# A change to a kernel

A Trainium2 kernel in raw Bass. Each change is traced through the code before it is run; then its result is given, and at the end why.

## The inputs

From the reference program:

~~~python
D_MODEL = 1024
BATCH = 1
SEQ = 256
DEPTH = 2
GRID_W = 64
CTX_LEN = 256
D_MIX = D_MODEL
GROUP_W = D_MIX // 4
GLA_HEADS = 4
GLA_DV = GROUP_W // GLA_HEADS
GLA_DK = GLA_DV // 2
GLA_QK_W = GLA_HEADS * GLA_DK
GLA_GATE_RANK = 16
GLA_GATE_NORM = 16.0
GLA_CHUNK = 64
CONF_WIDTH = 31
SC_WIDTH = 3
POOL_WINDOWS = (2, 4, 8, 16)
POOL_GROUPS = 4
POOL_GW = GROUP_W // POOL_GROUPS
N_GROUPS = 4
EXPERTS_PER_GROUP = 8
N_EXPERTS = N_GROUPS * EXPERTS_PER_GROUP
TOP_K_INNER = 2
D_EXPERT = D_MODEL // 2
MOE_BLOCK = 256
NORM_EPS = 1e-6
IN_SPLITS = (GLA_QK_W, GLA_QK_W, GROUP_W, GROUP_W, GLA_GATE_RANK, GLA_GATE_RANK,
             2 * GROUP_W, GROUP_W, GROUP_W, GROUP_W, GROUP_W)
N_IN = 2 * GLA_QK_W + 2 * GLA_GATE_RANK + 8 * GROUP_W
kernel_name = 'hybrid_parallel_group_flow_block'
_drawn_inputs = setup_inputs
def setup_inputs(seed: int = 0) -> dict:
    key = jax.random.key(seed)
    keys = iter(jax.random.split(key, 32))
    def rnd(shape, scale):
        return jax.random.normal(next(keys), shape, jnp.float32) * scale
    L, D = DEPTH, D_MODEL
    return {
        'x': rnd((BATCH, SEQ, D), 1.0),
        'c': rnd((BATCH, D), 1.0),
        'ctx': rnd((BATCH, CTX_LEN, D), 1.0),
        'c_ctx': rnd((D,), 1.0),
        'w_mod': rnd((L, D, 6 * D), 0.5 * D ** -0.5),
        'b_mod': rnd((L, 6 * D), 0.02),
        'g_norm1': 1.0 + rnd((L, D), 0.05),
        'g_norm2': 1.0 + rnd((L, D), 0.05),
        'w_in': rnd((L, D, N_IN), D ** -0.5),
        'gla_w_gate_f': rnd((L, GLA_GATE_RANK, GLA_QK_W), GLA_GATE_RANK ** -0.5),
        'gla_b_gate_f': rnd((L, GLA_QK_W), 0.1),
        'gla_w_gate_b': rnd((L, GLA_GATE_RANK, GLA_QK_W), GLA_GATE_RANK ** -0.5),
        'gla_b_gate_b': rnd((L, GLA_QK_W), 0.1),
        'gla_g_out': 1.0 + rnd((L, GROUP_W), 0.05),
        'conf_w_dw': rnd((L, CONF_WIDTH, GROUP_W), CONF_WIDTH ** -0.5),
        'conf_b_dw': rnd((L, GROUP_W), 0.02),
        'conf_ln_g': 1.0 + rnd((L, GROUP_W), 0.05),
        'conf_ln_b': rnd((L, GROUP_W), 0.02),
        'sc_w_dw': rnd((L, SC_WIDTH, GROUP_W), SC_WIDTH ** -0.5),
        'pool_w': rnd((L, POOL_GROUPS, POOL_GW, POOL_GW), POOL_GW ** -0.5),
        'pool_scale': 1.0 + rnd((L, GROUP_W), 0.1),
        'w_out': rnd((L, D_MIX, D), D_MIX ** -0.5),
        'router_w_group': rnd((L, D, N_GROUPS), D ** -0.5),
        'router_b_group': rnd((L, N_GROUPS), 0.01),
        'router_w_expert': rnd((L, D, N_EXPERTS), D ** -0.5),
        'router_b_expert': rnd((L, N_EXPERTS), 0.01),
        'expert_w_in': rnd((L, N_EXPERTS, D, 2 * D_EXPERT), D ** -0.5),
        'expert_w_out': rnd((L, N_EXPERTS, D_EXPERT, D), D_EXPERT ** -0.5),
        'g_final': 1.0 + rnd((D,), 0.05),
    }
def setup_inputs(seed=0):
    import zlib
    import numpy as np
    out = dict(_drawn_inputs(seed))
    spreads = {}
    factors = {'c_ctx': 2.983,
     'gla_w_gate_f': 2.752,
     'gla_b_gate_f': 5.475,
     'gla_w_gate_b': 3.403,
     'gla_b_gate_b': 8.0,
     'gla_g_out': 5.184,
     'conf_b_dw': 5.134,
     'conf_ln_g': 5.796,
     'conf_ln_b': 21.34,
     'router_b_group': 14.404,
     'router_b_expert': 21.91,
     'pool_scale': 3.177}
    for name, (base, spread) in spreads.items():
        noise = np.random.default_rng([zlib.crc32(name.encode()), seed]).standard_normal(out[name].shape)
        drawn = base * np.exp(spread * noise) if base else spread * noise
        out[name] = jnp.asarray(drawn.astype(out[name].dtype))
    for name, factor in factors.items():
        out[name] = (out[name] * factor).astype(out[name].dtype)
    return out
~~~

## The kernel

This version passes the check below. Parts that the changes do not touch are left out, as marked.

~~~python
import numpy as np
from contextlib import ExitStack
import concourse.bass as bass
from concourse import mybir
ALU = mybir.AluOpType
ACT = mybir.ActivationFunctionType
F32 = mybir.dt.float32
BF16 = mybir.dt.bfloat16
I32 = mybir.dt.int32
U32 = mybir.dt.uint32
AX_X = mybir.AxisListType.X
P = 128
D = 1024
KT = D // P
DEPTH = 2
SEQ = 256
CTX = 256
XT_TILES = SEQ // P
TILES = (SEQ + CTX) // P
GRID_W = 64
ROWS = SEQ // GRID_W
# ... lines 22 to 34 left out
NG = 4
# ... lines 36 to 41 left out
QTR = D // 4
# ... lines 43 to 50 left out
WIN = [(C_CONF, C_SC), (C_SC, C_XP), (C_XP, N_IN), (C_Q, C_G), (C_G, C_CONF)]
PADW = 8
# ... lines 53 to 65 stand in the diff
        return np.concatenate([rows[:, :, :, u:v].reshape(DEPTH, -1) for u, v in WIN], axis=1)
    if name == "w_out":
# ... lines 68 to 75 left out
    at = 0
# ... lines 77 to 88 left out
def constants():
# ... lines 90 to 118 left out
    key = np.tile(np.arange(P, dtype=np.float32)[:, None], (1, DEPTH))
# ... lines 120 to 122 left out
        for n, (e, at) in enumerate(FIXED[l].items()):
# ... lines 124 to 138 left out
    put("inv", inv.reshape(P, -1))
    return c
# ... lines 141 to 161 stand in the diff
            steps += [("next", 0), ("next", 1)]
    return steps + [("out", last, 0), ("out", last, 1), ("rms", last)]
def turned_jobs(name, i):
    return [((name, i, 0), "D"), ((name, i, 1), "D")]
def half_jobs(half):
    return [(("norm", 1, half, j), "AD"[j % 2]) for j in range(KT // 2)]
def scan_jobs(l, opened):
    readers = {"mod": "A", "next": "A", "o": "AD", "ty": "A", "out": "D", "pre": "D"}
    jobs = []
# ... lines 171 to 181 stand in the diff
        elif name != "pre" and not (name == "out" and opened):
            jobs.append(((name, *args), readers[name]))
    return jobs
def psum_jobs(l, opened=False):
    nt = layer_tiles(l)
    jobs = []
# ... lines 188 to 202 left out
    jobs += [(("var",), "A")]
# ... lines 204 to 211 stand in the diff
    jobs += [(("router",), "A")] * opened + [(("next", 2), "A")] * more + half_jobs(1) + [(("router",), "A")] * (not opened)
# ... lines 213 to 219 left out
class PsumJobs:
    def __init__(self, jobs):
        self.keys = [k for k, _ in jobs]
        self.readers = [c for _, c in jobs]
        self.at = {k: i for i, k in enumerate(self.keys)}
# ... lines 225 to 231 left out
        self.last = {}
        self.where = {}
        self.next = 0
    def lay_out(self, order):
        held = {b: -1 for b in range(8)}
        for key in order:
            i = self.at[key]
            b = BANK_OF.get(key[1:], min(held, key=held.get))
            self.where[key], self.last[key] = b, held[b]
# ... lines 241 to 266 stand in the diff
WRITTEN_OUT = 9
# ... lines 268 to 276 left out
def build(nc, t_in, out):
    ctx = ExitStack()
    with ctx:
        def sb(name, shape, dt=F32):
            return ctx.enter_context(nc.sbuf_tensor(name, shape, dt))
        def sem(name):
            return ctx.enter_context(nc.semaphore(name))
        SLOT = 4 * D
        ring = sb("ring", [P, 6 * SLOT])
        X = sb("resid", [P, TILES, D])
        gates = sb("gates", [P, 2, D])
        actT = sb("actT", [P, KT * TILES * P])
        work = sb("work", [P, 6144])
        states = sb("states", [P, SLOT])
        held = sb("held", [P, SLOT])
# ... lines 292 to 302 left out
        gnorm = sb("gnorm", [P, KT])
        bmod = sb("bmod", [P, 6, KT])
        first_bg = sb("first_bias_gain", [P, DEPTH, 3, KT])
        modv = sb("modv", [P, 2, 2, 2, KT])
        msb = sb("msb", [P, 1024])
        egate = sb("egate", [P, 2, QTR])
# ... lines 309 to 315 stand in the diff
        xtab = sb("xtab", [1, 3 * PLACES + 2], I32)
        xrow = egate[0:1, 1, 0:5 * PLACES + 2]
        gidx = sb("gidx", [P, 2], U32)
        banks = ctx.enter_context(nc.psum_tensor("bank", [P, 8, 512], F32))
# ... lines 320 to 328 left out
        def bc(ap, axis, n):
            v = ap.unsqueeze(axis)
            shape = list(v.shape)
            shape[axis] = n
            return v.broadcast_to(shape)
# ... lines 334 to 340 stand in the diff
                return [parts, cst[:, TAIL:TAIL + TAIL_N].rearrange("p (k n) -> p k n", k=2)]
# ... lines 342 to 346 left out
        aT = actT[:, :].rearrange("p (k t) -> p k t", k=KT)
# ... lines 348 to 352 left out
        sg, scb, scc, scp, glu, u, sca = [conv[:, 1024 * i:1024 * (i + 1)].rearrange("p (m t) -> p m t", m=2)
# ... lines 354 to 360 left out
        S = states[:, :].rearrange("p (i c n) -> p i c n", i=2, c=NCH)
# ... lines 362 to 375 left out
        class Small:
# ... lines 377 to 383 stand in the diff
        rstd = sm(TILES)
        sso = sm(TILES * HEADS)
# ... lines 386 to 392 stand in the diff
        pos = sm(2 * TILES).rearrange("p (j t) -> p j t", j=2)
# ... lines 394 to 411 left out
        inblk = work[:, 3584:4096].rearrange("p (n b) -> p n b", b=MAX_BLOCKS)
# ... lines 413 to 419 stand in the diff
        s_in = [sem("x_loaded"), sem("ctx_loaded")]
# ... lines 421 to 429 left out
        s_dve, s_act, s_pool = sem("vector_step"), sem("scalar_step"), sem("pool_step")
# ... lines 431 to 442 left out
        s_yc = sem("conf_rows_ready")
# ... lines 444 to 450 left out
        s_pre = sem("last_local_projection_made")
# ... lines 452 to 467 left out
        b_gath = [[sem(f"b_gathered{l}_{b}") for b in range(2)] for l in range(DEPTH)]
        s_xg = sem("s_first_blocks_on_chip")
# ... lines 470 to 476 stand in the diff
        s_gf = sem("final_gain_loaded")
        s_fin = sem("final_rows")
        s_out = sem("stored")
        jobs = PsumJobs([j for l in range(DEPTH) for j in psum_jobs(l)])
        jobs.lay_out([k for l in range(DEPTH) for k, _ in psum_jobs(l, opened=True)])
# ... lines 482 to 499 left out
        def got(eng, who, l, *key):
            eng.wait_ge(read_a if who == "A" else read_d, jobs.upto[jobs.at[(l,) + key]][who])
# ... lines 502 to 508 left out
        def summed(l, n):
            return sum(len(b) for b in BY_ROWS[:l]) + BY_ROWS[l].index(n) + 1
# ... lines 511 to 513 left out
        wout = t_in["w_out"]
# ... lines 515 to 519 left out
        def slot_view(key):
            s, _ = chunks.where[key]
# ... lines 522 to 632 left out
                done(dve.tensor_copy(xtab[0:1, 0:3 * PLACES + 1], bank[0:1, 0:3 * PLACES + 1]), "D", l, "lists")
# ... lines 634 to 636 left out
                done(dve.tensor_copy(xrow[0:1, 0:3 * PLACES + 2], bank[0:1, 0:3 * PLACES + 2]), "D", l, "lists")
# ... lines 638 to 707 left out
        def _(sp):
            sp.dma_start(craw[:, 0, :], t_in["c"][0].rearrange("(p k) -> p k", k=KT)).then_inc(s_c, 16)
            sp.dma_start(craw[:, 1, :], t_in["c_ctx"].rearrange("(p k) -> p k", k=KT)).then_inc(s_c, 16)
            sp.dma_start(X[:, 0:XT_TILES, :], t_in["x"][0].rearrange("(t p) d -> p t d", p=P)).then_inc(s_in[0], 16)
            sp.dma_start(X[:, XT_TILES:, :], t_in["ctx"][0].rearrange("(t p) d -> p t d", p=P)).then_inc(s_in[1], 16)
            for l in range(DEPTH):
                def half_chunk(s, h):
# ... lines 715 to 720 left out
                    sp.dma_start(halves(s)[h], src).then_inc(slot_ready[s], 16)
                for local, key in enumerate(stream(l)):
                    s, _ = chunks.where[key]
                    n = key[2]
                    if local >= (2 if l else 6):
                        sp.wait_ge(slot_ready[chunks.where[stream(l)[local - 2]][0]],
# ... lines 727 to 732 stand in the diff
                                sp.wait_ge(s_byrow, summed(l, freed_by[2]))
# ... lines 734 to 754 left out
                    sp.dma_start(dst, src).then_inc(slot_ready[s], 16)
                    if key == ((l, "win", 3) if l else (0, "wout", 0)):
                        if l:
                            sp.wait_ge(made, jobs.at[(l, "vec")] + 1)
                        else:
                            sp.wait_ge(s_byrow, summed(0, 7))
                        e, c = [k for k, v in HELD[l].items() if v == 9][0]
                        held_src = ewin[e + NE * l:e + NE * l + 1, c, :, :].rearrange("o p n -> (o p) n")
                        sp.dma_start(held[:, :], held_src).then_inc(slot_ready[9], 16)
# ... lines 764 to 769 stand in the diff
                def expert_chunk(e, c, s):
# ... lines 771 to 776 left out
                    sp.dma_start(dst, src).then_inc(slot_ready[s], 16)
# ... lines 778 to 781 left out
                for e, c in ahead:
                    s = expert_slot(e, c)
# ... lines 784 to 789 stand in the diff
                        sp.wait_ge(made, jobs.at[(l, "o", LAYER_T[l] - 1)] + 1)
                    elif s == 8:
                        sp.wait_ge(made, jobs.at[(l, "htok", LAYER_T[l] - 1, 1)] + 1)
                    elif s == 6:
                        sp.wait_ge(s_hd, 16 * sum(LAYER_T[:l + 1]))
# ... lines 795 to 799 left out
                    if l + 1 == DEPTH and s == 8:
                        sp.wait_ge(s_res, sum(LAYER_T))
# ... lines 802 to 822 left out
                else:
# ... lines 824 to 828 left out
                    sp.dma_start(gfin, t_in["g_final"].rearrange("(o d) -> o d", o=1).broadcast_to([P, D])).then_inc(s_gf, 16)
# ... lines 830 to 832 left out
            sp.wait_ge(s_out, 16 * XT_TILES)
        @block.gpsimd
        def _(pool):
            steps = [0]
            def link(ins):
                steps[0] += 1
                ins.then_inc(s_pool, 1)
                pool.wait_ge(s_pool, steps[0])
# ... lines 841 to 844 left out
            for l in range(DEPTH):
                nt = LAYER_T[l]
                vs = 2 if l < DEPTH - 1 else 1
                def store_gates(i):
                    g = i // 5
                    pool.wait_ge(s_gvec, 2 * l + g + 1)
# ... lines 851 to 865 stand in the diff
                    pool.wait_ge(s_gs, 16 * (2 * l + 2))
                    row = 4 * l + 2
                    for g in range(4):
                        pool.dma_start(egate[BLK * g:BLK * (g + 1), 0:vs, :],
                                       bc(gd[row:row + vs, QTR * g:QTR * (g + 1)], 0, BLK)).then_inc(s_eg5, 16)
# ... lines 871 to 874 left out
                if l == 0:
                    s, landed = chunks.where[(0, "mod", 1)]
                    pool.wait_ge(slot_ready[s], landed)
# ... lines 878 to 884 stand in the diff
                    a, b, src = pA, pB, pin[:, m, :]
# ... lines 886 to 945 left out
                for b in range(2):
                    pool.wait_ge(s_xg, 2 * l + b + 1)
                    stage(b, b)
                    if b == 0:
                        if l + 1 < DEPTH:
                            pool.wait_ge(made, jobs.at[(l, "nextT", 1, 1)] + 1)
                        pool.memset(ye[1], 0.0).then_inc(b_ye[l], 1)
                pool.wait_ge(s_tab, l + 1)
                pool.wait_ge(s_hd, 16 * sum(LAYER_T[:l + 1]))
# ... lines 955 to 957 left out
                count = blocks_in_all(pool)
# ... lines 959 to 967 left out
                if l + 1 < DEPTH:
# ... lines 969 to 975 stand in the diff
            def link(ins):
                steps[0] += 1
                ins.then_inc(s_act, 1)
                act.wait_ge(s_act, steps[0])
            def copy(o, i, func=ACT.Copy, **kw):
                return act.activation(o, i, func, **kw)
            act.dma_start(cst[:, 0:INV], t_in["consts"][:, 0:INV]).then_inc(s_cst, 16)
            for l in range(DEPTH):
                r = 3 * KT * l
                act.dma_start(bg_rows[r:r + 2 * KT, :],
                              t_in["b_mod"][l, 0:2 * D].rearrange("(r p) -> r p", p=P)).then_inc(s_bg, 16)
                act.dma_start(bg_rows[r + 2 * KT:r + 3 * KT, :],
                              t_in["g_norm1"][l].rearrange("(r p) -> r p", p=P)).then_inc(s_bg, 16)
            act.wait_ge(s_setup, 1)
            act.wait_ge(s_c, 32)
            for v in range(2):
                act.activation(csil[:, :, v], craw[:, v, :], ACT.Silu).then_inc(s_csil, 1)
# ... lines 993 to 995 left out
            def mod_rows(l, n):
                bank = take(act, l, "mod", n)
                rows = msb[:, :].rearrange("p (k q) -> p k q", k=KT)[:, :, 64 * (n % 2):64 * (n % 2 + 1)]
                done(copy(rows, bank[:, :].rearrange("p (q k) -> p k q", k=KT)), "A", l, "mod", n)
            def quarter_rows(l, q, name):
                half = slice(512 * (q % 2), 512 * (q % 2 + 1))
                done(copy(msb[:, half], take(act, l, name, q)), "A", l, name, q)
            def root_of_squares(l, n, t):
                if n == 1:
                    act.wait_ge(s_res, sum(LAYER_T[:l]) + t + 1)
                elif l and t < LAYER_T[l - 1]:
                    act.wait_ge(s_comb, sum(LAYER_T[:l - 1]) + t + 1)
# ... lines 1008 to 1010 left out
                copy(rstd[:, t:t + 1], ss[:, t:t + 1], ACT.Sqrt, bias=const("eps"), scale=1.0 / D).then_inc(s_ss, 1)
            def norm(l, tiles):
                for t in range(tiles):
                    if l == 0 and t % XT_TILES == 0:
                        act.wait_ge(s_in[t // XT_TILES], 16)
                    root_of_squares(l, 0, t)
            def second_norm(l, t):
# ... lines 1018 to 1023 stand in the diff
                    for v in range(2):
# ... lines 1025 to 1039 left out
            for l in range(DEPTH):
# ... lines 1041 to 1047 left out
                if l == 0:
# ... lines 1049 to 1051 left out
                    for q in range(4):
# ... lines 1053 to 1056 left out
                        for v in range(2):
                            part = aT[:, 2 * q, 256 * v:256 * v + 256]
# ... lines 1059 to 1064 stand in the diff
                for m in range(2):
                    bank = take(act, l, "cgate", m)
                    done(copy(sg[:, m, 0:N], bank[:, 0:N], ACT.Sigmoid), "A", l, "cgate", m)
                for m in range(2):
                    bank = take(act, l, "scb", m)
                    done(copy(scb[:, m, 0:N], bank[:, 0:N]), "A", l, "scb", m)
# ... lines 1071 to 1079 stand in the diff
                    ins = copy(pin[:, m, 0:POOL_X].rearrange("p (r w) -> p r w", r=ROWS)[:, :, PADW:PADW + GRID_W],
# ... lines 1081 to 1084 left out
                bank = take(act, l, "z")
# ... lines 1086 to 1091 stand in the diff
                    ins = copy(o, bank[:, :].rearrange("p (t d c) -> p t d c", t=2, d=2), ACT.Abs)
                    done(ins, "A", l, "zw", i)
# ... lines 1094 to 1096 left out
                copy(flat, flat, ACT.Ln, bias=1.0).then_inc(s_lab, 1)
                got(act, "D", l, "mean")
                copy(sg[:, :, 0:N], glu[:, :, 0:N], ACT.Square).then_inc(s_sq, 1)
# ... lines 1100 to 1113 left out
                for t in range(TILES):
# ... lines 1115 to 1121 stand in the diff
                    if t == 0:
                        act.wait_ge(s_un, l + 1)
                        for m in range(2):
                            copy(glu[:, m, 0:N], glu[:, m, 0:N], ACT.Silu, bias=chv[:, m, V_LB:V_LB + 1],
                                 scale=chv[:, m, V_LG:V_LG + 1]).then_inc(s_yc, 1)
# ... lines 1127 to 1131 left out
                def rows_T(t):
# ... lines 1133 to 1135 left out
                def squares(t):
                    bank = take(act, l, "o", t)
                    sq = ex[:, t % 2, 0:2, :].rearrange("p t c -> p (t c)")
                    if t >= 2:
                        act.wait_ge(s_y, sum(LAYER_T[:l]) + t - 1)
                    done(copy(sq, bank[:, 0:256], ACT.Square), "A", l, "o", t)
# ... lines 1142 to 1149 stand in the diff
                        stages[k[0]](k[1])
# ... lines 1151 to 1154 left out
                for g in range(2):
                    rows = slice(64 * g, 64 * g + NE + NG)
# ... lines 1157 to 1168 left out
                copy(r4[1][:, 0:nt, :], r4[0][:, 0:nt, :], ACT.Exp).then_inc(s_eg, 1)
                act.wait_ge(s_ddh, 2 * l + 2)
                copy(rr[3][:, 0:nt], rr[2][:, 0:nt], ACT.Exp).then_inc(s_eg, 1)
# ... lines 1172 to 1174 left out
                for b in range(2):
                    bank = take(act, l, "first", b)
                    copy(xg[:, b, :], bank[:, 0:QTR]).then_inc(s_xg, 1)
                act.wait_ge(s_xt, l + 1)
                count = blocks_in_all(act)
# ... lines 1180 to 1189 left out
        def _(pe):
            mm = pe.matmul
            tr = pe.transpose
            freed = {"A": 0, "D": 0}
            def clear(l, *key):
                p = jobs.last[(l,) + key]
                if p >= 0:
                    for c in jobs.readers[p]:
                        if jobs.upto[p][c] > freed[c]:
                            freed[c] = jobs.upto[p][c]
                            pe.wait_ge(read_a if c == "A" else read_d, freed[c])
                return PS[jobs.where[(l,) + key]]
# ... lines 1202 to 1206 left out
            def chunk(l, *key):
                s, v = chunks.where[(l,) + key]
                pe.wait_ge(slot_ready[s], v)
                return slot_view((l,) + key)
# ... lines 1211 to 1215 left out
            def mod_product(l, n, name="mod"):
                w = chunk(l + (name == "next"), "mod", n)
                bank = open_(l, name, n)
                for k in range(KT):
                    g = 32 * (k % 4)
                    ins = mm(bank[g:g + 32, :], csil[:, k, :], w[:, k, :], start=k < 4, stop=k >= 4)
                ins.then_inc(made, 1)
            def mod_T(l, i, name="mod"):
                got(pe, "A", l, name, 2 * i + 1)
                for h in range(2):
                    bank = open_(l, name + "T", i, h)
                    for k in range(4):
                        ins = tr(bank[:, k * P:(k + 1) * P], msb[:, (4 * h + k) * P:(4 * h + k + 1) * P], ident)
                    ins.then_inc(made, 1)
# ... lines 1230 to 1267 left out
            for l in range(DEPTH):
# ... lines 1269 to 1277 left out
                if l == 0:
                    def turned(t, k):
# ... lines 1280 to 1395 left out
                for t in range(TILES):
# ... lines 1397 to 1405 left out
                    for m in range(2):
                        bank = open_(l, "pm", m)
                        rows = pin[:, m, 0:POOL_X].rearrange("p (r w) -> p r w", r=ROWS)[:, :, PADW:PADW + GRID_W]
                        ins = mm(bank[:, 0:SEQ], poolw[:, m, :], rows, start=True, stop=True)
                        if nt == TILES:
# ... lines 1411 to 1420 stand in the diff
                        bank = open_(l, name, d)
# ... lines 1422 to 1434 left out
                def rows_T(t):
# ... lines 1436 to 1440 left out
                def scores(t):
# ... lines 1442 to 1450 left out
                def outputs(t):
# ... lines 1452 to 1460 left out
                    for h in range(HEADS):
                        ins = mm(bank[:, DV * h:DV * (h + 1)], scm[:, 0, h * P:(h + 1) * P],
# ... lines 1463 to 1489 stand in the diff
                    if name in stages:
# ... lines 1491 to 1650 left out
                count = blocks_in_all(pe)
# ... lines 1652 to 1663 left out
        def _(dve):
            steps = [0]
# ... lines 1666 to 1669 left out
            def link(ins):
                dve.wait_ge(s_dve, step(ins))
            tt = dve.tensor_tensor
            ts = dve.tensor_scalar
            stt = dve.scalar_tensor_tensor
# ... lines 1675 to 1683 left out
            def quarter(l, q, at, *key):
                half = mt[:, :, 4 * (q % 2):4 * (q % 2) + 4]
                rows = take(dve, at, *key)[:, :].rearrange("p (j g c) -> p c j g", j=4, g=4)[:, 0:2, :, :]
# ... lines 1687 to 1692 left out
                ks = slice(2 * q, 2 * q + 2)
                link(tt(modv[:, 0, :, :, ks], half.rearrange("p v (i k) -> p i v k", i=2),
                        bc(first_bg[:, l, 0:2, ks], 2, 2), ALU.add))
# ... lines 1696 to 1719 stand in the diff
                        bank = take(dve, l, "modT", i, h)
                        rows = bank[:, :].rearrange("p (k g c) -> p c k g", k=4, g=4)[:, 0:2, :, :]
                        done(dve.tensor_reduce(mt[:, :, 4 * h:4 * h + 4], rows, AX_X, ALU.add), "D", l, "modT", i, h)
                    got(dve, "D", l, "modT", i, 1)
                b = bc(bmod[:, i, :], 1, 2)
                if i in (2, 5):
                    tt(gvec[:, i // 5, :, :], sums, b, ALU.add).then_inc(s_gvec, 1)
                    dve.wait_ge(s_gvec, 2 * l + i // 5 + 1)
# ... lines 1728 to 1735 stand in the diff
                    bank = take(dve, l, "norm", 0, k)
# ... lines 1737 to 1752 left out
            def taps(dst, src, m, row, width, both, bias):
                c = width // 2
                def part(kind):
# ... lines 1756 to 1777 left out
            def run_chains(chains):
                last = [0] * len(chains)
# ... lines 1780 to 1789 left out
                dve.wait_ge(s_dve, steps[0])
            for l in range(DEPTH):
# ... lines 1792 to 1804 left out
                if l == 0:
                    def plain(k):
                        done(dve.tensor_copy(aT[:, k, :], take(dve, 0, "norm", 0, k)), "D", 0, "norm", 0, k)
                    for k in (1, 3, 5):
                        plain(k)
                    for q in range(4):
                        quarter(0, q, 0, "modT", q)
                        for v in range(2):
                            k = 2 * q + 1
                            part = aT[:, k, 256 * v:256 * v + 256]
                            ins = ts(part, part, modv[:, 0, 1, v, k:k + 1], modv[:, 0, 0, v, k:k + 1], ALU.mult, ALU.add)
# ... lines 1816 to 1821 stand in the diff
                for m in range(2):
# ... lines 1823 to 1831 left out
                for m in range(2):
# ... lines 1833 to 1838 stand in the diff
                    ins = tt(scp[:, m, 0:N], bank[:, 0:N], scc[:, m, 0:N], ALU.mult)
# ... lines 1840 to 1885 left out
                for m in range(2):
                    bank = take(dve, l, "pm", m)
                    done(ts(u[:, m, 0:N], bank[:, 0:N], chv[:, m, V_PS:V_PS + 1], None, ALU.mult),
                         "D", l, "pm", m)
# ... lines 1890 to 1895 stand in the diff
                    q = qkvg[:, :, 0:QK_W]
                    k = qkvg[:, :, QK_W:2 * QK_W]
                    qt = TILES if nt == TILES else nt
# ... lines 1899 to 1905 stand in the diff
                    for par in range(2):
# ... lines 1907 to 1925 left out
                for n in range(1, NCH):
                    for d in range(2):
                        c, p = ORDER[d][n], ORDER[d][n - 1]
# ... lines 1929 to 1934 stand in the diff
                        masked(t + 1)
# ... lines 1936 to 1949 left out
                def residual(t, h):
# ... lines 1951 to 1960 left out
                        ins.then_inc(s_res, 1)
# ... lines 1962 to 1968 stand in the diff
                        stages[name](*args)
# ... lines 1970 to 1975 left out
                def turn(k):
# ... lines 1977 to 1997 left out
                count = blocks_in_all(dve)
# ... lines 1999 to 2001 left out
                for t in range(nt):
# ... lines 2003 to 2005 left out
                    part = banks[:, a:a + 4, QTR * (t % XT_TILES):QTR * (t % XT_TILES + 1)]
# ... lines 2007 to 2035 left out
~~~

## The check

Each version is built for the chip and then run in the instruction-level simulator with its race detector on. The run must end, and the outputs must be finite and agree with the reference within bounds. A version can fail by a data race, a semaphore race, a deadlock, NaN or inf, wrong values, a read of memory that it has not written, or a refusal by the build. The simulator fills memory that was never written with NaN and refuses most reads of bytes that still belong to an earlier tile. The race detector takes semaphore waits and drains, with what follows from them, as order. Queue order serves between TensorE's matmuls and transposes, except in the row-tile case below; on another engine it does not order a compute instruction's write after an earlier compute instruction's read, whatever the distance. It also counts as data races, when nothing orders them, two engines on one PSUM bank and 32-partition quadrant, reads included; two matmuls from different row tiles of one tiling mode into one bank and quadrant; and two Pool instructions in which different Q7 cores both read or both write the same 16 partitions, the cores being counted from each operand's start partition. A wait on an engine's compute instruction covers its earlier compute instructions. Most reads of SBUF or PSUM bytes last written under another tensor's name are refused, padding included.

## Change 1, to the kernel above

~~~diff
--- before.py
+++ after.py
@@ -53,13 +53,16 @@
 PX = GRID_W + 2 * PADW
 POOL_X = ROWS * PX
 POOL_N = POOL_X + CTX + 2 * PADW
-BY_ROWS = [(4, 7, 5, 6), (4, 5, 6, 7)]
+BY_ROWS = [(10, 11, 4, 7, 5, 6), (4, 5, 6, 7, 8, 9, 10, 11)]
 def in_chunks(name, a):
     if name == "w_mod":
         first = a[:, :, 0:2 * D].reshape(DEPTH, P, KT, 2, 4, 256).transpose(0, 4, 1, 2, 3, 5)
         rest = a[:, :, 2 * D:].reshape(DEPTH, P, KT, 8, 512).transpose(0, 3, 1, 2, 4)
         rest = rest.reshape(DEPTH, 8, P, -1)
-        rest[:, 0:4] = a[:, :, 2 * D:4 * D].reshape(DEPTH, D, 2, P, 2, 4).transpose(0, 2, 4, 3, 5, 1).reshape(DEPTH, 4, P, -1)
+        turned = a[:, :, 2 * D:].reshape(DEPTH, D, 4, P, 2, 4).transpose(0, 2, 4, 3, 5, 1).reshape(DEPTH, 8, P, -1)
+        for l in range(DEPTH):
+            for n in BY_ROWS[l]:
+                rest[l, n - 4] = turned[l, n - 4]
         return np.concatenate([first.reshape(DEPTH, 4, P, -1), rest], axis=1)
     if name == "w_in":
         rows = a.reshape(DEPTH, KT, P, N_IN).transpose(0, 2, 1, 3)
@@ -141,21 +144,23 @@
 def gla_steps(l):
     nt = layer_tiles(l)
     last = nt - 1
-    steps = [("scores", 0), ("scores", 1), ("pre", 0, 0), ("pre", 0, 1), ("o", 0), ("mod", 10), ("mod", 11)]
+    if nt == XT_TILES:
+        return [("scores", 0), ("scores", 1), ("pre", 0, 1), ("pre", 1, 0), ("o", 0), ("pre", 1, 1), ("o", 1),
+                ("sum", 5), ("ty", 0), ("out", 0, 0), ("out", 0, 1), ("rms", 0), ("ty", 1), ("out", 1, 0), ("out", 1, 1),
+                ("turn", 0), ("modu", 0), ("rms", 1)]
+    steps = [("scores", 0), ("scores", 1), ("pre", 0, 0), ("pre", 0, 1), ("o", 0)]
     for t in range(1, nt):
         if t + 1 < nt:
             steps.append(("scores", t + 1))
         steps.append(("o", t))
         if t == 1:
-            steps.append(("modT", 5))
+            steps.append(("sum", 5))
         if t == 3:
             steps.append(("nextT", 0))
         steps += [("ty", t - 1), ("pre", t, 0)]
         outs = [("out", t - 1, 0), ("out", t - 1, 1)]
         if t < last:
             steps += [("pre", t, 1)] + outs
-        elif nt == XT_TILES:
-            steps += outs + [("rms", 0), ("ty", t), ("pre", t, 1), ("turn", 0), ("modu", 0)]
         else:
             steps += [("rms", 0), ("rms", 1), ("ty", t), ("pre", t, 1), ("turn", 0), ("modu", 0)] + outs + [("rms", 2)]
         if t == 2:
@@ -171,11 +176,11 @@
     for name, *args in gla_steps(l):
         if name == "scores":
             jobs += [(("score", args[0], 0), "D"), (("score", args[0], 1), "D")]
-        elif name in ("modT", "nextT"):
+        elif name == "nextT":
             jobs += turned_jobs(name, args[0])
         elif name == "turn":
             jobs += half_jobs(args[0])
-        elif name in ("rms", "modu"):
+        elif name in ("rms", "modu", "sum"):
             continue
         elif name == "pre" and opened:
             jobs.append((("out", *args), "D"))
@@ -204,8 +209,11 @@
     jobs += [(("cum", i), "A") for i in range(4)] + [(("dec",), "A")]
     jobs += [(("qkv", 0), "A"), (("pm", 0), "D"), (("pm", 1), "D"), (("qkv", 1), "A")]
     jobs += [(("qkv", 2), "A"), (("qkv", 3), "A")]
-    jobs += [(("mod", 8), "A"), (("mod", 9), "A")]
-    jobs += [(("tq", 0), "A"), (("tk", 0), "A")] + turned_jobs("modT", 4) + [(("tq", 1), "A"), (("tk", 1), "A")]
+    if l == 0:
+        jobs += [(("mod", 8), "A"), (("mod", 9), "A")]
+    else:
+        jobs += [(("out", 0, 0), "D")] * opened
+    jobs += [(("tq", 0), "A"), (("tk", 0), "A")] + turned_jobs("modT", 4) * (l == 0) + [(("tq", 1), "A"), (("tk", 1), "A")]
     jobs += [(("kv", t, par), "D") for t in (2, 3, 0, 1) for par in range(2)]
     jobs += scan_jobs(l, opened)
     more = l + 1 < DEPTH
@@ -241,26 +249,26 @@
             held[b] = i
 class Ring:
     def __init__(self):
-        self.count = [0] * 12
+        self.count = [0] * 13
         self.where = {}
     def add(self, key, slot):
-        self.count[slot] += 32 if slot >= 10 else 16
+        self.count[slot] += 32 if slot in (10, 11) else 16
         self.where[key] = (slot, self.count[slot])
 def stream(l):
     keys = [(l, "win", n) for n in (0, 1, 2, 4, 3)]
     if l == 0:
-        keys = [(0, "mod", 0)] + keys[0:1] + [(0, "mod", n) for n in (1, 2, 3)] + keys[1:]
-        keys += [(0, "mod", n) for n in (7, 4, 5, 6)] + [(0, "wout", 0), (0, "mod", 9), (0, "mod", 8)]
+        keys = [(0, "mod", 0)] + keys[0:1] + [(0, "mod", n) for n in (1, 2, 10, 3, 11)] + keys[1:]
+        keys += [(0, "mod", n) for n in (7, 4, 5, 6)] + [(0, "wout", 0), (0, "mod", 9), (0, "mod", 8), (0, "wout", 1)]
     else:
         keys += [(l, "mod", n) for n in (4, 5, 6, 7)] + [(l, "wout", 0), (l, "mod", 8), (l, "mod", 9)]
-    keys += [(l, "wout", 1), (l, "mod", 10), (l, "mod", 11)]
+        keys += [(l, "wout", 1), (l, "mod", 10), (l, "mod", 11)]
     if l + 1 < DEPTH:
         keys += [(l + 1, "mod", n) for n in range(4)]
     return keys
 def stream_slots(l):
-    slots = [3, 0, 2, 1, 3, 1, 2, 3, 0] if l == 0 else [0, 1, 2, 3, 0]
+    slots = [3, 0, 2, 1, 9, 3, 12, 1, 2, 3, 0] if l == 0 else [0, 1, 2, 3, 0]
     slots += ([9, 1, 2, 1, 3, 2, 1] if l == 0 else [1, 2, 1, 3, 2, 1, 3])
-    return slots + ([1, 0, 2] + [0, 2, 0, 2] if l + 1 < DEPTH else [1, 0, 3])
+    return slots + ([1] + [0, 2, 0, 2] if l + 1 < DEPTH else [1, 3, 0])
 GROUPS = [(0, 1, 2), (3, 4, 5), (8, 6, 7)]
 HELD = [{(NE - 1, 0): 9}, {(3, 0): 9, (3, 1): 10, (3, 2): 11}]
 ALWAYS = 4
@@ -309,7 +317,7 @@
         gvec = sb("gvec", [P, 2, 2, KT])
         csil = sb("csil", [P, KT, 32])
         craw = sb("craw", [P, 2, KT])
-        small = sb("small", [P, 240])
+        small = sb("small", [P, 256])
         gtab = sb("gtab", [P, MAX_BLOCKS + 4], I32)
         tabt = sb("tabt", [P, MAX_BLOCKS])
         tabw = sb("tabw", [P, MAX_BLOCKS])
@@ -334,7 +342,7 @@
         ident = const("ident")
         ones = const("ones")
         slot = [ring[:, s * SLOT:(s + 1) * SLOT] for s in range(6)] + [states[:, :], work[:, 6144 - SLOT:], actT[:, :],
-                                                                 held[:, :]]
+                                                                 held[:, :], None, None, work[:, 0:SLOT]]
         def halves(s):
             parts = arena[:, 0:2 * D].rearrange("p (k n) -> p k n", k=2)
             if s == 11:
@@ -377,7 +385,7 @@
             at = 0
             def __call__(self, n):
                 self.at += n
-                assert self.at <= 240
+                assert self.at <= 256
                 return small[:, self.at - n:self.at]
         sm = Small()
         ss = sm(TILES)
@@ -386,7 +394,7 @@
         ro = sm(TILES * HEADS)
         warm = sm(1)
         dec = sm(2 * NCH).rearrange("p (i c) -> p i c", i=2)
-        mt, mt3 = [sm(2 * KT).rearrange("p (v k) -> p v k", v=2) for _ in range(2)]
+        mt, mt3, mt5 = [sm(2 * KT).rearrange("p (v k) -> p v k", v=2) for _ in range(3)]
         r4 = [sm(TILES * NG).rearrange("p (t n) -> p t n", t=TILES) for _ in range(4)]
         rr = [sm(TILES) for _ in range(8)]
         wt = sm(2 * TILES).rearrange("p (j t) -> p j t", j=2)
@@ -413,7 +421,7 @@
         oneh = work[:, 4096:5120].rearrange("p (n s) -> p n s", s=P)
         rows2 = work[:, 5120:6144].rearrange("p (n w b) -> p n w b", w=2, b=MAX_BLOCKS)
         made, read_a, read_d = sem("made"), sem("read_a"), sem("read_d")
-        slot_ready = [sem(f"slot_ready{s}") for s in range(10)] + [sem("slot_in_parts_ready"), sem("second_slot_in_parts_ready")]
+        slot_ready = [sem(f"slot_ready{s}") for s in range(10)] + [sem("slot_in_parts_ready"), sem("second_slot_in_parts_ready"), sem("normed_rows_slot_ready")]
         s_c = sem("conditions_loaded")
         s_cst = sem("constants_loaded")
         s_inv = sem("window_counts_loaded")
@@ -470,7 +478,7 @@
         s_gend = sem("gathers_over")
         s_mark = sem("pool_goes_on")
         s_paced = sem("stream_goes_on")
-        s_crow = sem("conditions_in_each_row_loaded")
+        s_crow = [sem(f"conditions_in_each_row_loaded{l}") for l in range(DEPTH)]
         s_silrow = sem("silu_c_in_each_row")
         s_byrow = sem("modulation_chunk_summed_by_rows")
         s_comb = sem("combined")
@@ -727,6 +735,8 @@
                                    chunks.where[stream(l)[local - 2]][1])
                     if local >= 4:
                         before = max((i for i in range(local) if stream_slots(l)[i] == s), default=None)
+                        if s == 12:
+                            sp.wait_ge(made, jobs.at[(0, "norm", 0, KT - 1)] + 1)
                         if before is not None:
                             freed_by = stream(l)[before]
                             if freed_by[1] == "mod" and freed_by[2] in BY_ROWS[l]:
@@ -764,6 +774,9 @@
                         if l:
                             sp.wait_ge(s_xn, norm_base(l, 0) + TILES)
                             half_chunk(10, 0)
+                    if key == (0, "mod", 2):
+                        for v, c in enumerate((t_in["c"][0], t_in["c_ctx"])):
+                            sp.dma_start(gates[:, v, :], c.rearrange("(o d) -> o d", o=1).broadcast_to([P, D])).then_inc(s_crow[0], 16)
                     if key == (0, "mod", 1):
                         dst, src = first_win
                         sp.dma_start(dst[:, 4:, :], src[:, 4:, :]).then_inc(s_win0, 16)
@@ -784,6 +797,8 @@
                     key = [k for k in stream(l) if chunks.where[k][0] == s][-1] if s < 4 else None
                     if s == 5 or key == (l, "wout", 0):
                         sp.wait_ge(s_pre, l + 1)
+                    elif s < 4 and key[1] == "mod" and key[0] == l and key[2] in BY_ROWS[l]:
+                        sp.wait_ge(s_byrow, summed(l, key[2]))
                     elif s < 4:
                         sp.wait_ge(made, jobs.at[last_use(key)] + 1)
                     elif s == 4:
@@ -851,15 +866,11 @@
                     row = 2 * (2 * l + g)
                     pool.dma_start(gd[row:row + 2, :].rearrange("v (p k) -> p v k", k=KT),
                                    gvec[:, g, :, :]).then_inc(s_gs, 16)
-                def load_conditions(l):
-                    rows = [(l, t_in["c"][0])]
-                    if l == 0:
-                        rows.append((1, t_in["c_ctx"]))
-                    for v, c in rows:
-                        pool.dma_start(gates[:, v, :], c.rearrange("(o d) -> o d", o=1).broadcast_to([P, D])).then_inc(s_crow, 16)
+                def load_condition(l):
+                    pool.dma_start(gates[:, l, :], t_in["c"][0].rearrange("(o d) -> o d", o=1).broadcast_to([P, D])).then_inc(s_crow[l], 16)
                 def load_gates():
                     pool.wait_ge(s_gs, 16 * (2 * l + 1))
-                    pool.wait_ge(s_byrow, summed(l, BY_ROWS[l][-1]))
+                    pool.wait_ge(s_byrow, summed(l, 6 if l == 0 else 9))
                     row = 4 * l
                     pool.dma_start(gates[:, 0:vs, :], bc(gd[row:row + vs, :], 0, P)).then_inc(s_gb, 16)
                 def load_expert_gates():
@@ -878,7 +889,6 @@
                     pool.wait_ge(s_setup, 6)
                     load_params(pool, 0)
                     pool.dma_start(cst[:, INV:CONST_N], t_in["consts"][:, INV:]).then_inc(s_inv, 16)
-                    load_conditions(0)
                 n = POOL_N if nt == TILES else POOL_X
                 for m in range(2):
                     got(pool, "A", l, "pool", m)
@@ -969,7 +979,7 @@
                     got(pool, "D", l, "routerT")
                     load_modulation(pool, l + 1)
                     load_params(pool, l + 1)
-                    load_conditions(l + 1)
+                    load_condition(l + 1)
         @block.scalar
         def _(act):
             steps = [0]
@@ -1018,6 +1028,10 @@
                 root_of_squares(l, 1, t)
                 act.wait_ge(s_rstd, norm_base(l, 1) + t + 1)
                 act.activation(xn[:, t, :], X[:, t, :], ACT.Copy, scale=rstd[:, t:t + 1]).then_inc(s_xn, 1)
+            def silu_rows(l):
+                act.wait_ge(s_crow[l], 16 * (2 - l))
+                c_rows = gates[:, l:2, :]
+                copy(c_rows, c_rows, ACT.Silu).then_inc(s_silrow, 1)
             def modulate(l):
                 for k in range(0, KT, 2):
                     bank = take(act, l, "norm", 0, k)
@@ -1059,6 +1073,8 @@
                             ins = copy(part, part, ACT.Identity, bias=modv[:, 0, 0, v, 2 * q:2 * q + 1],
                                        scale=modv[:, 0, 1, v, 2 * q:2 * q + 1])
                         ins.then_inc(s_even, 1)
+                        if q == 1:
+                            silu_rows(0)
                 else:
                     act.wait_ge(s_quarter, 8)
                     modulate(l)
@@ -1071,9 +1087,8 @@
                 for m in range(2):
                     bank = take(act, l, "scc", m)
                     done(copy(scc[:, m, 0:N], bank[:, 0:N]), "A", l, "scc", m)
-                act.wait_ge(s_crow, 16 * (l + 2))
-                c_rows = gates[:, l:2, :]
-                copy(c_rows, c_rows, ACT.Silu).then_inc(s_silrow, 1)
+                if l:
+                    silu_rows(l)
                 act.wait_ge(s_setup, 4 + 2 * (l + 1))
                 for m in range(2):
                     bank = take(act, l, "pool", m)
@@ -1086,6 +1101,8 @@
                 for t in range(TILES):
                     ins = copy(zT[0:2 * RANK, t * P:(t + 1) * P], bank[2 * RANK * t:2 * RANK * (t + 1), 0:P])
                 done(ins, "A", l, "z")
+                if l == 0:
+                    act.wait_ge(s_byrow, summed(0, 11))
                 for i in range(2):
                     bank = take(act, l, "zw", i)
                     o = lab[:, :, 2 * i:2 * i + 2, :].rearrange("p d t c -> p t d c")
@@ -1115,7 +1132,7 @@
                     bank = take(act, l, "qkv", t)
                     a = 0 if t < nt else QK_W
                     done(copy(qkvg[:, t, a:512], bank[:, a:512]), "A", l, "qkv", t)
-                    if t == TILES - 1:
+                    if t == TILES - 1 and l == 0:
                         act.wait_ge(s_byrow, summed(l, BY_ROWS[l][-1]))
                         mod_rows(l, 8)
                         mod_rows(l, 9)
@@ -1142,8 +1159,7 @@
                     act.wait_ge(s_so, n_y + t + 1)
                     so = sso[:, HEADS * t:HEADS * (t + 1)]
                     copy(so, so, ACT.Sqrt, bias=const("eps"), scale=1.0 / DV).then_inc(s_ro, 1)
-                stages = {"o": squares, "ty": rows_T, "mod": lambda n: mod_rows(l, n),
-                          "next": lambda q: quarter_rows(l, q, "next"),
+                stages = {"o": squares, "ty": rows_T, "next": lambda q: quarter_rows(l, q, "next"),
                           "rms": lambda t: second_norm(l, t), "modu": lambda half: modulate_half(l, half)}
                 for k in gla_steps(l):
                     if k[0] in stages:
@@ -1411,10 +1427,29 @@
                             ins = mm(bank[:, SEQ:SEQ + CTX], poolw[:, m, :],
                                      pin[:, m, POOL_X + PADW:POOL_X + PADW + CTX], start=True, stop=True)
                         ins.then_inc(made, 1)
-                mod_product(l, 8)
-                mod_product(l, 9)
+                branch = [aT[:, 0, :], aT[:, 1, :], glu[:, 0, :], glu[:, 1, :], sca[:, 0, :], sca[:, 1, :],
+                          u[:, 0, :], u[:, 1, :]]
+                def product(bank, t, h, ks):
+                    wa, wb = chunk(l, "wout", 0), chunk(l, "wout", 1)
+                    for k in ks:
+                        w = wa if k >= 4 else wb
+                        ins = mm(bank[:, :], branch[k][:, t * P:(t + 1) * P], w[:, k % 4, 512 * h:512 * h + 512],
+                                 start=k == 4, stop=k == 1, skip_group_check=True)
+                    return ins
+                def project_local(t, h):
+                    if t == h == 0:
+                        got(pe, "D", l, "pm", 1)
+                        pe.wait_ge(s_yc, 2 * (l + 1))
+                    ins = product(clear(l, "out", t, h), t, h, (4, 5, 6, 7, 2, 3))
+                    if t == nt - 1 and h:
+                        ins.then_inc(s_pre, 1)
+                if l == 0:
+                    mod_product(l, 8)
+                    mod_product(l, 9)
+                else:
+                    project_local(0, 0)
                 for d in range(2):
-                    if d:
+                    if d and l == 0:
                         mod_T(l, 4)
                     pe.wait_ge(s_qd, 2 * l + d + 1)
                     for name, j in (("tq", 0), ("tk", 1)):
@@ -1463,27 +1498,10 @@
                                  qkvg[:, t, 256 + DV * h:256 + DV * (h + 1)], start=False, stop=True,
                                  skip_group_check=True)
                     ins.then_inc(made, 1)
-                branch = [aT[:, 0, :], aT[:, 1, :], glu[:, 0, :], glu[:, 1, :], sca[:, 0, :], sca[:, 1, :],
-                          u[:, 0, :], u[:, 1, :]]
-                def product(bank, t, h, ks):
-                    wa, wb = chunk(l, "wout", 0), chunk(l, "wout", 1)
-                    for k in ks:
-                        w = wa if k >= 4 else wb
-                        ins = mm(bank[:, :], branch[k][:, t * P:(t + 1) * P], w[:, k % 4, 512 * h:512 * h + 512],
-                                 start=k == 4, stop=k == 1, skip_group_check=True)
-                    return ins
-                def project_local(t, h):
-                    if t == h == 0:
-                        got(pe, "D", l, "pm", 1)
-                        pe.wait_ge(s_yc, 2 * (l + 1))
-                    ins = product(clear(l, "out", t, h), t, h, (4, 5, 6, 7, 2, 3))
-                    if t == nt - 1 and h:
-                        ins.then_inc(s_pre, 1)
                 def project_scan(t, h):
                     got(pe, "A", l, "ty", t)
                     product(in_order(l, "out", t, h), t, h, (0, 1)).then_inc(made, 1)
                 stages = {"scores": scores, "o": outputs, "ty": rows_T, "out": project_scan, "pre": project_local,
-                          "mod": lambda n: mod_product(l, n), "modT": lambda i: mod_T(l, i),
                           "next": lambda n: mod_product(l, n, "next"), "nextT": lambda i: mod_T(l, i, "next"),
                           "turn": lambda half: half_T(l, half)}
                 for name, *args in gla_steps(l):
@@ -1696,24 +1714,26 @@
                 stt(modv[:, 0, 1, :, ks], modv[:, 0, 1, :, ks], 1.0, bc(first_bg[:, l, 2, ks], 1, 2), ALU.add,
                     ALU.mult).then_inc(s_quarter, 1)
                 dve.wait_ge(s_quarter, 4 * l + q + 1)
+            def sums_of(l, i):
+                return mt5 if i == 5 and l == 0 else mt3 if i in (3, 5) else mt
             def sum_by_rows(l, n, v, last=True):
                 s, ready = chunks.where[(l, "mod", n)]
                 dve.wait_ge(slot_ready[s], ready)
                 dve.wait_ge(s_silrow, l + 1)
-                sums = mt if n < 6 else mt3
+                sums = sums_of(l, n // 2)
                 for j in range(4):
                     at = 4 * (n % 2) + j
                     part = slot[s][:, D * j:D * (j + 1)]
-                    ins = dve.tensor_tensor_reduce(part if last else msb[:, :], part, gates[:, max(v, l), :],
+                    spare = work[:, 5 * D:6 * D] if n > 9 else msb[:, :]
+                    ins = dve.tensor_tensor_reduce(part if last else spare, part, gates[:, max(v, l), :],
                                                    1.0, 0.0, ALU.mult, ALU.add, sums[:, v, at:at + 1])
                     if not last:
                         link(ins)
                 if last:
                     ins.then_inc(s_byrow, 1)
             def shift_scale(l, i):
-                sums = mt
-                if i in (2, 3):
-                    sums = mt if i == 2 else mt3
+                sums = sums_of(l, i)
+                if 2 * i in BY_ROWS[l]:
                     dve.wait_ge(s_byrow, max(summed(l, 2 * i), summed(l, 2 * i + 1)))
                 else:
                     for h in range(2):
@@ -1728,8 +1748,8 @@
                 elif i == 3:
                     link(tt(modv[:, 1, 0, :, :], sums, b, ALU.add))
                 else:
-                    link(tt(mt, mt, b, ALU.add))
-                    stt(modv[:, 1, 1, :, :], mt, 1.0, bc(gnorm[:, :], 1, 2), ALU.add,
+                    link(tt(sums, sums, b, ALU.add))
+                    stt(modv[:, 1, 1, :, :], sums, 1.0, bc(gnorm[:, :], 1, 2), ALU.add,
                         ALU.mult).then_inc(s_modv, 1)
             def modulate(l):
                 for k in range(1, KT, 2):
@@ -1816,6 +1836,12 @@
                         ins.then_inc(s_odd, 1)
                         if q == 0:
                             plain(KT - 1)
+                        elif q == 1:
+                            sum_by_rows(0, 10, 0, False)
+                        elif q == 2:
+                            sum_by_rows(0, 10, 1)
+                        else:
+                            sum_by_rows(0, 11, 0, False)
                 else:
                     dve.wait_ge(s_quarter, 8)
                     modulate(l)
@@ -1833,6 +1859,8 @@
                     chains += taps(u, glu, m, 0, CONF_K, nt == TILES, chv[:, m, V_CB:V_CB + 1])
                 run_chains(chains)
                 dve.sem_inc(s_u, 1)
+                if l == 0:
+                    sum_by_rows(0, 11, 1)
                 for m in range(2):
                     bank = take(dve, l, "scx", m)
                     got(dve, "A", l, "scc", m)
@@ -1890,6 +1918,10 @@
                 if l:
                     sum_by_rows(l, 7, 0)
                 shift_scale(l, 3)
+                if l:
+                    sum_by_rows(l, 8, 0)
+                    sum_by_rows(l, 9, 0)
+                    shift_scale(l, 4)
                 got(dve, "A", l, "qkv", TILES - 1)
                 for d in range(2):
                     got(dve, "A", l, "cum", 2 * d + 1)
@@ -1899,7 +1931,8 @@
                     stt(ex[:, 3 * d, 0:qt, :], q[:, 0:qt, :], DK ** -0.5, ex[:, 3 * d, 0:qt, :], ALU.mult, ALU.mult)
                     tt(ex[:, 3 * d + 1, :, :], k, ex[:, 3 * d + 1, :, :], ALU.mult)
                     tt(ex[:, 3 * d + 2, :, :], k, ex[:, 3 * d + 2, :, :], ALU.mult).then_inc(s_qd, 1)
-                shift_scale(l, 4)
+                if l == 0:
+                    shift_scale(l, 4)
                 heads = const("heads")
                 got(dve, "A", l, "dec")
                 for t in (2, 3, 0, 1):
@@ -1929,6 +1962,8 @@
                         v = step(stt(S[:, d, c, :], S[:, d, p, :], dec[:, d, c:c + 1], S[:, d, c, :], ALU.mult, ALU.add))
                     dve.wait_ge(s_dve, v)
                 dve.sem_inc(s_S, 1)
+                if l:
+                    sum_by_rows(l, 10, 0)
                 def rows(t):
                     bank = take(dve, l, "o", t)
                     if t + 1 < nt:
@@ -1962,7 +1997,11 @@
                 def turned_next(i):
                     for h in range(2):
                         quarter(l + 1, 2 * i + h, l, "nextT", i, h)
-                stages = {"o": rows, "out": residual, "modT": lambda i: shift_scale(l, i), "nextT": turned_next,
+                def last_sums(i):
+                    if l:
+                        sum_by_rows(l, 11, 0)
+                    shift_scale(l, i)
+                stages = {"o": rows, "out": residual, "sum": last_sums, "nextT": turned_next,
                           "rms": lambda t: invert_rms(l, 1, t), "modu": lambda half: modulate_half(l, half)}
                 for name, *args in gla_steps(l):
                     if name in stages:
~~~

### Trace

1. The hunks, in order.
- `BY_ROWS` gains 10, 11 (layer 0) and 8 to 11 (layer 1); `in_chunks` turns exactly those chunks.
- `gla_steps(1)` gets its own list; "mod" and "modT" steps become "sum".
- `psum_jobs`: layer 1 loses mod 8, 9 and modT 4, and opens `out 0 0` before `tq`.
- `Ring`, `stream`, `stream_slots`: slot 12 and a new order.
- `small` grows from 240 to 256; `mt5` is new; slot 12 is `work[:, 0:SLOT]`; a 13th `slot_ready`; `s_crow` becomes two semaphores.
- SP: a wait before slot 12, condition loads after mod 2, an expert wait on `s_byrow`.
- Pool: condition loads and the `load_gates` wait.
- ACT: `silu_rows`, a wait before `zw`, layer-1 mod rows removed.
- PE: `project_local` hoisted, layer-1 mod products removed.
- DVE: `sums_of`, `spare`, early sums in both layers.

2. Host layout. `a[:, :, 2*D:]` has 4096 = 4·128·2·4 columns. The transpose gives (DEPTH, 4, 2, P, 4, D), then eight chunks, so column p·8 + 4h + j goes to partition p. The untouched form stores p·8 + k through `"p (q k) -> p k q"`. Layer 0 keeps 8 and 9 untouched, and these are the two that still go through PE. The layouts agree.

3. Slot lists. Layer 0 has 23 keys: mod0→3, win0→0, mod1→2, mod2→1, mod10→9, mod3→3, mod11→12, win1→1, win2→2, win4→3, win3→0, mod7→9, mod4→1, mod5→2, mod6→1, wout0→3, mod9→2, mod8→1, wout1→1, then 0, 2, 0, 2. The slots number 11+7+5 = 23. Layer 1 has 15 keys and 5+7+3 = 15 slots: mod8→1, mod9→3, wout1→1, mod10→3, mod11→0. `slot` has index 12 after two `None`, and `slot_ready` has 13 entries. `Ring.add` adds 16 for slot 12, which one DMA gives.

4. Counts of `s_byrow`. Layer 0: 10→1, 11→2, 4→3, 7→4, 5→5, 6→6. Layer 1: 7 to 14. DVE sums 10 at q 1 and 2, and 11 at q 3 and after `s_u`, before the others. The order matches.

5. Does slot 9 get overwritten early? mod7 finds mod10 before it and waits for count 1. Only the `last` call of chunk 10 gives that increment, on its last instruction. The held expert load waits `summed(0, 7)` = 4. Both reuses are ordered. What else used `held` at the very start is not printed; nothing printed does.

6. Does mod11 land on live rows in `work[0:4096]`? SP waits `made` for norm 0, KT-1. DVE takes `plain(KT - 1)` after q 0, which suggests this norm is the last; the PE order is left out. The next printed touch is the Abs at `zw`, where ACT now waits for `s_byrow` 2, given after the in-place pass over chunk 11. The owners of the rest of `work` are on left-out lines; the wait placed before `zw` is the printed guard.

7. `spare = work[:, 5*D:6*D]` is written only for v = 0 of 10 and 11, each instruction linked. It is 5120:6144, disjoint from slot 12. `msb`, which ACT fills with mod 2 at that time, is thereby avoided. The routing views there come later in the layer.

8. Could the start deadlock? DVE at q 1 waits `s_silrow` 1 and slot 9. ACT at q 1 needs that quarter, which DVE finished before its sum, then `s_crow[0]` = 32, issued by SP after mod2 at local 3. mod10 is local 4 and has no predecessor. mod3 at local 5 waits only for mod0's product, and SP's norm wait at local 6 comes after every chunk mod0 to mod3 is issued. No cycle. ACT at `zw` waits for DVE after `s_u`; the conv chains need ACT work that is earlier on its queue. It advances.

9. Conditions. Layer 0: two DMAs give 32 = 16·(2-0); layer 1: one gives 16. Each layer has its own semaphore, so no later increment can satisfy an earlier wait. `load_gates` in layer 0 waits 6, the last sum. In layer 1 it writes only row 0 (`vs` = 1), while sums 10 and 11 read row 1. No overlap.

10. Accumulators. Layer 0: i 2, 4→`mt`, 3→`mt3`, 5→`mt5`. The quarters write `mt`, which no longer holds group 5. Layer 1: 4→`mt`, 5→`mt3`. Sum 8 overwrites `mt` after `shift_scale(2)` waited on `s_gvec`; sum 10 overwrites `mt3` after the linked add of group 3. The v = 1 half in layer 1 is stale but was written in layer 0, and only finite unused values come of it.

11. Layer 1 stream against PE. wout1 in slot 1 waits for sum 8 (count 11). PE's `project_local(0, 0)` waits for wout1, `pm` and `s_yc`. DVE reaches sums 8 and 9 after `pm` and sum 7 without any later PE product; mod9 is issued before wout1. mod10 waits for 12, mod11 for win3. ACT gives `s_yc` at qkv 0 and no longer waits on `s_byrow` at t 3. All edges point backwards.

12. PSUM. Opened order in layer 1: out 0 0, tq, tk, kv, scores, out 0 1, out 1 0, o 0, out 1 1, o 1, ty 0, ty 1. Each opened output carries a high job index, so `min(held)` avoids its bank; four banks are left to rotate. `made` order follows the other list: o 0, o 1, ty 0, out 0 0, out 0 1, ty 1, out 1 0, out 1 1, turn; PE issues in that order and ACT and DVE take it so. `s_pre` comes with (1, 1), the last pre. The forced entries of `BANK_OF` are left out.

13. Readers in the new list: ACT's `rms 0` follows ty 0 and needs `s_res` from out 0 1, which PE makes before ty 1. Turn 0 still follows rms 0 and precedes rms 1. `masked(1)` still follows o 0's bank. No hang appears.

14. Expert loads in layer 1: slot 0's last key is mod11 (count 14) and slot 3's is mod10 (13), both guarded by the new branch; slot 2 keeps `s_pre`, slot 1 its last use. In layer 0 slots 0 and 2 end with next-layer keys, for which `key[0] == l` is false, so they keep the PE wait.

15. `small` grows by 16 columns for exactly the 16 of `mt5`, 64 bytes per partition.

16. Weighing: no fault follows from the printed lines. The riskiest new access is mod11's DMA into `work[:, 0:SLOT]`, closed in front by the wait on norm KT-1 and behind by ACT's wait for `summed(0, 11)`. The residue is unprinted aliases of `work` and `held`. The forecast is a pass.

Verdict before the run: it passes the check (chance of passing: 71 in 100).

### Result

The version passed the check. It also gave the right result on a Trainium2 chip.

## Why change 1 passed

A near version failed with a data race:

~~~text
RaceCondition: Single-core race (core 0)
WRITE(msb) without proper synchronization with prior op WRITE(msb) which is DVE instruction #26, but this WRITE is only synchronized with DVE instructions through #23.
Prior Instruction I-5285 : DVE TENSOR_TENSOR_REDUCE wait:S[vector_step]>=3 out=[dt.float32@msb_set:[[1024, 128], [1, 1024]], dt.float32@small_set+90:[[256, 128], [1, 1]]] in=[dt.float32@held_set+1024:[[4096, 128], [1, 1024]], dt.float32@gates_set:[[2048, 128], [1, 1024]], 0, 1] isa_opcode=174 verify=True op_name=TENSOR_TENSOR_REDUCE rd1_en=True subdim=0 shape=CustomDveShape.TTSS imm2=0.0 row=1 perf_max=0 stateful=False 
[cut]
~~~

From that version to this one (the hunks that bear on the fault; 4 others are left out):

~~~diff
--- before.py
+++ after.py
@@ -1725,5 +1725,6 @@
                     at = 4 * (n % 2) + j
                     part = slot[s][:, D * j:D * (j + 1)]
-                    ins = dve.tensor_tensor_reduce(part if last else msb[:, :], part, gates[:, max(v, l), :],
+                    spare = work[:, 5 * D:6 * D] if n > 9 else msb[:, :]
+                    ins = dve.tensor_tensor_reduce(part if last else spare, part, gates[:, max(v, l), :],
                                                    1.0, 0.0, ALU.mult, ALU.add, sums[:, v, at:at + 1])
                     if not last:
~~~

The fragile place is the scratch output of the early layer-0 sums.
- With `last=False`, `sum_by_rows` throws away its product rows.
- The passing version sends them to `work[:, 5 * D:6 * D]` when `n > 9`, and to `msb` otherwise.

In the near version every such call wrote `msb`. Its message names a DVE TENSOR_TENSOR_REDUCE with output `msb`, inputs `held` at 1024 and `gates` at 0. That is chunk 10 in slot 9, `v = 0`, `j = 1`. Another WRITE(msb) is synchronized only through DVE #23, not #26. The message does not name the other writer. Likely it is an ACT copy of a modulation quarter, because ACT fills `msb` through `mod_rows` or `quarter_rows` and the early sums now run between quarters.

The rule comes from the message and the stated check: two engines may not write the same bytes without a wait between them.

In the kernel before the change, sums used `msb` only for chunks 4 to 7. ACT's `act.wait_ge(s_byrow, summed(l, BY_ROWS[l][-1]))` stood before its refill for chunk 8. The new scratch is columns 5120 to 6143, outside slot 12's 0 to 4095, and `link` orders its successive writes.

The message shows nothing about the split of `s_crow`.

The trace in hindsight. The forecast was right. Step 7 decided it: it saw that `spare` keeps the early sums off `msb` while ACT is filling it, which is very likely the collision the near version hit, though the message leaves the other writer unnamed. Step 16 ranked chunk 11's DMA into `work` as the riskiest access; no run shown tests that place alone. Steps 5, 6, 7 and 12 rested partly on left-out lines: early users of `held`, other views of `work`, the layer-0 quarter loop, and `BANK_OF`. The passing run settles these doubts for the simulator, and the correct result on the chip adds its own evidence for that run.

To carry over. When a reduction is moved earlier in a kernel, check its discarded full-size output as well as its inputs and sums: the scratch buffer may still be in use by another engine at the new time, with the protecting wait placed only later.
